# A change to a kernel

A Trainium2 kernel in raw Bass. Each change is traced through the code before it is run; then its result is given, and at the end why.

## The inputs

From the reference program:

~~~python
D_MODEL = 1024
BATCH = 1
SEQ = 512
DEPTH = 1
DEC_BATCH = 8
DEC_SEQ = 1
PAST_LEN = 2048
PAGE_SIZE = 128
N_META = 16
GLA_HEADS = 4
GLA_DK = 64
GLA_DV = 128
GLA_LOWRANK = 16
GLA_GATE_TAU = 16.0
GLA_CHUNK = 64
SWA_HEADS = 8
SWA_KV_HEADS = 2
SWA_HEAD_DIM = 64
SWA_GROUP = SWA_HEADS // SWA_KV_HEADS
WINDOW = 128
SWA_BLOCK = 128
NUM_BUCKETS = 32
MAX_DISTANCE = 128
N_EXPERTS = 32
TOP_K = 4
D_FF = 1024
SWIGLU_ALPHA = 1.702
SWIGLU_LIMIT = 7.0
MOE_BLOCK = 128
RMS_EPS = 1e-6
GLA_QK = GLA_HEADS * GLA_DK
GLA_V = GLA_HEADS * GLA_DV
SWA_Q = SWA_HEADS * SWA_HEAD_DIM
SWA_KV = SWA_KV_HEADS * SWA_HEAD_DIM
MIX_WIDTH = GLA_V + SWA_Q
IN_SIZES = (GLA_QK, GLA_QK, GLA_V, GLA_V, GLA_LOWRANK, SWA_Q, SWA_KV, SWA_KV)
D_IN = GLA_QK * 2 + GLA_V * 2 + GLA_LOWRANK + SWA_Q + SWA_KV * 2
kernel_name = "hymba_gla_swa_sink_moe_step"
_drawn_inputs = setup_inputs
def setup_inputs(seed: int = 0) -> dict:
    key = jax.random.key(seed)
    ks = iter(jax.random.split(key, 32))
    f32 = jnp.float32
    def nrm(shape, scale=1.0):
        return jax.random.normal(next(ks), shape, f32) * scale
    def gain(shape):
        return 1.0 + nrm(shape, 0.1)
    return {
        "x_prompt": nrm((BATCH, SEQ, D_MODEL)),
        "x_sample": nrm((DEC_BATCH, DEC_SEQ, D_MODEL)),
        "state_gla": nrm((DEPTH, DEC_BATCH, GLA_HEADS, GLA_DK, GLA_DV)),
        "cache_swa_k": nrm((DEPTH, DEC_BATCH, WINDOW, SWA_KV_HEADS, SWA_HEAD_DIM)),
        "cache_swa_v": nrm((DEPTH, DEC_BATCH, WINDOW, SWA_KV_HEADS, SWA_HEAD_DIM)),
        "meta_tokens": nrm((N_META, D_MODEL)),
        "rel_bias_table": nrm((NUM_BUCKETS, SWA_HEADS), 0.5),
        "g_mix": gain((DEPTH, D_MODEL)),
        "w_in": nrm((DEPTH, D_MODEL, D_IN), D_MODEL ** -0.5),
        "w_a_up": nrm((DEPTH, GLA_LOWRANK, GLA_QK), GLA_LOWRANK ** -0.5),
        "b_a": nrm((DEPTH, GLA_QK), 0.1),
        "g_gla_out": gain((DEPTH, GLA_DV)),
        "g_swa_out": gain((DEPTH, SWA_Q)),
        "attn_sinks": nrm((DEPTH, SWA_HEADS), 0.5),
        "w_out": nrm((DEPTH, MIX_WIDTH, D_MODEL), MIX_WIDTH ** -0.5),
        "g_ffn": gain((DEPTH, D_MODEL)),
        "w_router": nrm((DEPTH, D_MODEL, N_EXPERTS), D_MODEL ** -0.5),
        "b_router": nrm((DEPTH, N_EXPERTS), 0.01),
        "w_up": nrm((DEPTH, N_EXPERTS, D_MODEL, 2 * D_FF), D_MODEL ** -0.5),
        "b_up": nrm((DEPTH, N_EXPERTS, 2 * D_FF), 0.01),
        "w_down": nrm((DEPTH, N_EXPERTS, D_FF, D_MODEL), D_FF ** -0.5),
        "b_down": nrm((DEPTH, N_EXPERTS, D_MODEL), 0.01),
        "g_final": gain((D_MODEL,)),
    }
def setup_inputs(seed=0):
    import zlib
    import numpy as np
    out = dict(_drawn_inputs(seed))
    spreads = {}
    factors = {'attn_sinks': 8.0, 'b_up': 8.0, 'b_down': 8.0}
    for name, (base, spread) in spreads.items():
        noise = np.random.default_rng([zlib.crc32(name.encode()), seed]).standard_normal(out[name].shape)
        drawn = base * np.exp(spread * noise) if base else spread * noise
        out[name] = jnp.asarray(drawn.astype(out[name].dtype))
    for name, factor in factors.items():
        out[name] = (out[name] * factor).astype(out[name].dtype)
    return out
~~~

## The kernel

This version passes the check below. Parts that the changes do not touch are left out, as marked.

~~~python
import math
from contextlib import ExitStack
import concourse.bass as bass
from concourse import mybir
F32 = mybir.dt.float32
F32R = mybir.dt.float32r
BF16 = mybir.dt.bfloat16
I32 = mybir.dt.int32
U32 = mybir.dt.uint32
ALU = mybir.AluOpType
ACT = mybir.ActivationFunctionType
AX = mybir.AxisListType.X
P = 128
D = 1024
KT = D // P
SEQ, META, NS = 512, 16, 8
SMALL = META + NS
PT = SEQ // P
NTILE = PT + 1
T = SMALL + SEQ
HALF = T // 2
TOK = SEQ + NS
GH, DK, DV, LOWRANK, CHUNK = 4, 64, 128, 16, 64
QH, KVH, HD, WIN = 8, 2, 64, 128
NE, TOPK, FF = 32, 4, 1024
# ... lines 26 to 35 left out
SUB = 64
MAXBLK = NE + TOK * TOPK // SUB
BLKS = MAXBLK + 3
EXTRA = (TOK - 1) // SUB
FAR = 65536.0
UNIT = 2048
UPU, DNU = 8, 4
UPB = UPU + DNU
HF = D // 2
SQRT_HD = HD ** -0.5
NVEC = 2 * KT + 2
SLOT = [9, 11, 10, 5, 6, 0, 1, 2, 3, 4, 7, 8]
def moe_layer(nc, x_prompt, x_sample, state_gla, cache_k, cache_v, meta, bias_tab, g_mix, w_in, w_a_up, b_a,
# ... lines 49 to 57 left out
    with ExitStack() as ctx:
        def sem(name):
            return ctx.enter_context(nc.semaphore(name))
        base = (nc.sbuf_base + 31) // 32 * 32
        room = (nc.sbuf_usable_end - base) // 32 * 32
        ctx.enter_context(nc.sbuf_tensor("arena", [P, (room - 64) // 4], F32))
        class Region:
            def __init__(self, start, end):
                self.at, self.end = start, end
            def __call__(self, name, shape, dt=F32):
                n = math.prod(shape[1:]) * (2 if dt == BF16 else 4)
                t = nc.alloc_sbuf_tensor_at(name, list(shape), dt, offset=base + self.at)
                self.at += (n + 31) // 32 * 32
                assert self.at <= self.end, (name, self.at, self.end)
                return t
        RAW0, SPL0 = 0, UPB * UNIT * 4
        WORK0 = SPL0 + 8 * UNIT * 4
        KEEP0 = WORK0 + 9 * D * 4
        END = room - 64
# ... lines 77 to 93 stand in the diff
        far_half = keep("far_half", [P, 1])
        row_idx = keep("row_idx", [P, 1], I32)
        out_idx = keep("out_idx", [P, 1], I32)
        out_idx_all = keep("out_idx_all", [P, BLKS], I32)
        R = Region(RAW0, SPL0)
        raw = R("raw", [P, UPB, UNIT])
        R = Region(SPL0, SPL0 + KT * T * 4)
# ... lines 101 to 108 left out
        R = Region(SPL0 + KT * T * 4, WORK0 - 4 * D)
# ... lines 110 to 131 left out
        R = Region(RAW0, SPL0)
# ... lines 133 to 139 left out
        R = Region(SPL0, KEEP0)
# ... lines 141 to 151 left out
        B = Region(gla0 + 3 * 2 * T * 4, R.at)
        skew_src = B("skew_src", [P, QH, 3 * P])
        ks_rows = R("ks_rows", [P, NTILE, 2, P])
        gv0 = R.at
        v_gate = R("v_gate", [P, NTILE, 2, GH * DV])
# ... lines 157 to 163 stand in the diff
        gaT = R("gaT", [P, T])
        m_keep = R("m_keep", [P, NTILE, NE], BF16)
        vecT = R("vecT", [P, NVEC])
# ... lines 167 to 175 left out
        before = R("before", [P, P], BF16)
        ones_b = R("ones_b", [P, P], BF16)
# ... lines 178 to 241 left out
        zT = nc.alloc_sbuf_tensor_at("zT", [P, 2, T], F32, offset=base + gla0 + 6 * 2 * T * 4)
        z_l = nc.alloc_sbuf_tensor_at("z_l", [P, 2, T], F32, offset=base + gla0 + 3 * 2 * T * 4)
        scan_keep = nc.alloc_sbuf_tensor_at("scan_keep", [P, T], F32, offset=base + gla0 + 4 * 2 * T * 4)
# ... lines 245 to 256 stand in the diff
        colp_psum, colp_copied = sem("colp_psum"), sem("colp_copied")
        rowp_psum, gv_copied, sig_made, sv_copied, gate_made = (
            sem("rowp_psum"), sem("gv_copied"), sem("sig_made"), sem("sv_copied"), sem("gate_made"))
        soft_ready, decay_ready, exps_ready, gla_ready = sem("soft_ready"), sem("decay_ready"), sem("exps_ready"), sem("gla_ready")
        rowsT_psum, rowsT_copied, kv_psum, state_made = sem("rowsT_psum"), sem("rowsT_copied"), sem("kv_psum"), sem("state_made")
        a_psum, a_masked, o_psum, o_copied = sem("a_psum"), sem("a_masked"), sem("o_psum"), sem("o_copied")
        diags_made, outer_psum, s_state_made = sem("diags_made"), sem("outer_psum"), sem("s_state_made")
        ksT_psum, ksT_copied, s_score_psum, s_shifted, s_exp, s_probs = (
            sem("ksT_psum"), sem("ksT_copied"), sem("s_score_psum"), sem("s_shifted"), sem("s_exp"), sem("s_probs"))
        s_pT_psum, s_pT_copied, s_pv_psum, s_o_copied = sem("s_pT_psum"), sem("s_pT_copied"), sem("s_pv_psum"), sem("s_o_copied")
        score_psum, max_ready, exp_done, pT_psum, pT_copied, pv_psum, pv_copied = (
            sem("score_psum"), sem("max_ready"), sem("exp_done"), sem("pT_psum"), sem("pT_copied"), sem("pv_psum"), sem("pv_copied"))
        m_var, m_root, mix_ready, mixT_psum, mixT_ready, out_psum, small_made = (
            sem("m_var"), sem("m_root"), sem("mix_ready"), sem("mixT_psum"), sem("mixT_ready"), sem("out_psum"), sem("small_made"))
        x2_var, x2_root, h2_ready, h2_stored = sem("x2_var"), sem("x2_root"), sem("h2_ready"), sem("h2_stored")
        h2T_psum, h2T_ready, part_psum, part_copied, lg_psum, top_ready, gate_exp, routed = (
            sem("h2T_psum"), sem("h2T_ready"), sem("part_psum"), sem("part_copied"), sem("lg_psum"), sem("top_ready"), sem("gate_exp"), sem("routed"))
        pos_psum, over_made, over_psum, table_made = sem("pos_psum"), sem("over_made"), sem("over_psum"), sem("table_made")
# ... lines 275 to 289 stand in the diff
        t_loaded, t_diags, t_pairs = [sem(f"t_loaded{t}") for t in range(NTILE)], sem("t_diags"), sem("t_pairs")
        t_rest_loaded, T_REST = ld_x, 32
        ld_gfinal, t_summed, t_root, t_y, t_stored = sem("ld_gfinal"), sem("t_summed"), sem("t_root"), sem("t_y"), sem("t_stored")
        dve_own, act_own, pool_own = sem("dve_own"), sem("act_own"), sem("pool_own")
        def bc(ap, axis, shape):
            return ap.unsqueeze(axis).to_broadcast(list(shape))
        def head(h):
            return slice(DK * (h % 2), DK * (h % 2) + DK), h // 2
        COLP = ([("ga", w_a_cols, 0), ("sk", w_a_cols, SK - GA), ("z0", None, 0), ("z1", None, P)]
# ... lines 299 to 307 left out
        class Own:
            def __init__(self, eng, s, start=0):
                self.eng, self.s, self.start, self.n = eng, s, start, 0
            def step(self, ins):
                ins.then_inc(self.s, 1)
                self.n += 1
                return ins
            def settle(self):
                self.eng.wait_ge(self.s, self.start + self.n)
# ... lines 317 to 323 stand in the diff
        def block_count(e):
            return e.value_load(NB_ROW, min_val=NE, max_val=MAXBLK)
        def scattered_blocks(e):
            return e.value_load(blk_row[0:1, 2 * BLKS + 1:2 * BLKS + 2], min_val=NE - 1, max_val=MAXBLK - 1)
        def sent_blocks(e):
            return e.value_load(blk_row[0:1, 2 * BLKS + 2:2 * BLKS + 3], min_val=NE - 2, max_val=MAXBLK - 2)
        def expert(e, b):
            if isinstance(b, int) and b == 0:
                return 0
            at = slice(b, b + 1) if isinstance(b, int) else bass.ds(b, 1)
            return e.value_load(blk_row[0:1, at], min_val=0, max_val=NE - 1)
        def is_new(e, b):
            at = slice(BLKS + b, BLKS + b + 1) if isinstance(b, int) else bass.ds(b + BLKS, 1)
            return e.value_load(blk_row[0:1, at], min_val=0, max_val=1)
        def column(b):
            return slice(b, b + 1) if isinstance(b, int) else bass.ds(b, 1)
# ... lines 340 to 345 stand in the diff
            own = Own(pool, pool_own)
            made = Own(pool, consts)
            pool.memset(ident[:], 0.0).then_inc(pool_own, 1)
# ... lines 349 to 353 left out
            made.do(pool.affine_select(out=ident[:], in_=ident[:], compare_op=ALU.not_equal, fill=1.0, base=0,
                               pattern=[[-1, P]], channel_multiplier=1))
            pool.memset(w_a_sb[:], 0.0).then_inc(w_a_cleared, 1)
            pool.memset(b_col[:], 0.0).then_inc(w_a_cleared, 1)
            pool.memset(skew_src[:, :, 0:P], MASKED).then_inc(flanks, 1)
            pool.memset(skew_src[:, :, 2 * P:3 * P], MASKED).then_inc(flanks, 1)
            made.do(pool.affine_select(out=before[:], in_=before[:], compare_op=ALU.is_gt, fill=0.0, base=0,
                               pattern=[[1, P]], channel_multiplier=-1))
            own.do(pool.affine_select(out=same_chunk[:], in_=same_chunk[:], compare_op=ALU.is_ge, fill=0.0, base=0,
                                      pattern=[[1, P]], channel_multiplier=-1))
            made.do(pool.memset(same_chunk[0:CHUNK, CHUNK:P], 0.0))
            made.do(pool.affine_select(out=row_ok[:], in_=row_ok[:], compare_op=ALU.is_ge, fill=0.0, base=-META,
                               pattern=[[0, 1]], channel_multiplier=1))
            made.do(pool.memset(ones_b[:], 1.0))
            made.do(pool.memset(ones_f[:], 1.0))
            made.do(pool.iota(slots_row[:], pattern=[[1, P]], base=0, channel_multiplier=0,
# ... lines 370 to 379 stand in the diff
                first = SEQ - META if t == 0 else P * (t - 1)
                made.do(pool.iota(slot_cols[:, t, 0:1], pattern=[[0, 1]], base=0, channel_multiplier=2,
                          allow_small_or_imprecise_dtypes=True))
                made.do(pool.memset(slot_cols[:, t, 1:2], 2.0 * first))
                made.do(pool.iota(slot_cols[:, t, 4:5], pattern=[[0, 1]], base=0, channel_multiplier=2 * TOPK,
                          allow_small_or_imprecise_dtypes=True))
                made.do(pool.memset(slot_cols[:, t, 5:6], 2.0 * TOPK * first))
            made.do(pool.memset(slot_cols[:, :, 2:4], 0.0))
            made.do(pool.memset(slot_cols[:, :, 2:3], -FAR))
            made.do(pool.memset(slot_cols[:, :, 7:8], -FAR))
            made.do(pool.memset(slot_rank[:], 0.0))
# ... lines 391 to 397 stand in the diff
            pool.memset(scan_keep[:, META:SMALL], 0.0).then_inc(scan_set, 1)
            pool.memset(scan_keep[:, SMALL:T:CHUNK], 0.0).then_inc(scan_set, 1)
            pool.wait_ge(rowp_psum, NROWP)
            made.do(pool.memset(zeros[:], 0.0))
# ... lines 402 to 405 left out
            pool.sem_inc(y_free, 1)
# ... lines 407 to 409 left out
            def gather(b):
# ... lines 411 to 418 left out
                pool.sem_inc(rows_asked, 1)
# ... lines 420 to 422 left out
            def scatter(b, out_idx, y_rows):
                pool.wait_ge(y_ready, b + 2)
# ... lines 425 to 434 left out
            nb = block_count(pool)
# ... lines 436 to 438 left out
            last = scattered_blocks(pool)
            with pool.Fori(2, last) as b:
                gather(b + 2)
                pool.wait_ge(scattered, 16 * b - 16)
                pool.sem_inc(y_free, 1)
                scatter(b - 1, out_idx, y_rows)
            last = scattered_blocks(pool)
# ... lines 446 to 448 left out
            pool.sem_inc(y_free, 1)
        @block.sync
        def _(sp):
            def load_up(e, j, cond):
                src = w_up[0, column(e)].rearrange("a (p c) n -> c p (a n)", c=UPU)[j]
                if cond is None:
                    sp.dma_start(raw[:, SLOT[j], :], src).then_inc(landed[j], 16)
                else:
                    sp.sem_inc(weights_asked, 1)
                    sp.dma_start(raw[:, SLOT[j], :], src, cond=cond).then_inc(landed[j], 16)
            def load_down(e, j, cond):
                src = w_down[0, column(e)].rearrange("a (p c r) n -> c p (a r n)", c=DNU, r=2)[j]
                if cond is None:
                    sp.dma_start(raw[:, SLOT[UPU + j], :], src).then_inc(landed[UPU + j], 16)
                else:
                    sp.sem_inc(weights_asked, 1)
                    sp.dma_start(raw[:, SLOT[UPU + j], :], src, cond=cond).then_inc(landed[UPU + j], 16)
            sp.dma_start(x_sb[0:META, 0, :], meta).then_inc(ld_x[0], 16)
            sp.dma_start(x_sb[META:SMALL, 0, :], x_sample.rearrange("b s d -> (b s) d")).then_inc(ld_x[0], 16)
            for i in range(PT):
# ... lines 469 to 477 stand in the diff
                for j0, j1 in ((0, WIN - 16), (WIN - 16, WIN - 1)):
                    sp.dma_start(dst[j0:j1, :, :], src[0, :, j0 + 1:j1 + 1].rearrange("b j g d -> j b (g d)")).then_inc(ld_sample, 16)
# ... lines 480 to 541 left out
            nb = block_count(sp)
# ... lines 543 to 580 left out
            for t, (n, first_row, token) in enumerate(parts):
                dst = y_s.rearrange("b s d -> (b s) d") if t == 0 else y_p[0, token:token + n, :]
# ... lines 583 to 586 left out
        def _(act):
            own = Own(act, act_own)
            with nc.allow_non_contiguous_dma(reason="columns of small tables"):
                act.dma_start(tab_sb[:], bias_tab).then_inc(ld_tables, 16)
                act.dma_start(hot_sb[:], bucket_hot).then_inc(ld_tables, 16)
                act.dma_start(vec_rows[0:KT, :], g_mix[0].rearrange("(k p) -> k p", p=P)).then_inc(ld_gmix, 16)
                act.dma_start(vec_rows[KT:KT + GH, :], g_gla[0:1, :].to_broadcast([GH, P])).then_inc(ld_gmix, 16)
                act.dma_start(vec_rows[KT + GH:2 * KT, :], g_swa[0].rearrange("(k p) -> k p", p=P)).then_inc(ld_gmix, 16)
                act.dma_start(vec_rows[2 * KT:NVEC, :], b_a[0].rearrange("(k p) -> k p", p=P)).then_inc(ld_gmix, 16)
# ... lines 596 to 606 left out
            act.sem_inc(skew_filled, 1)
            act.wait_ge(w_a_cleared, 2)
            with nc.allow_non_contiguous_dma(reason="columns of small tables"):
                for i in range(4):
                    act.dma_start(w_a_sb[32 * i:32 * i + LOWRANK, :], w_a_up[0]).then_inc(ld_small, 16)
                act.dma_start(b_col[0:NE, :], b_router[0].rearrange("(p a) -> p a", a=1)).then_inc(ld_small, 16)
                act.dma_start(sink_col[:], sinks[0].rearrange("(p a) -> p a", a=1)).then_inc(ld_small, 16)
# ... lines 614 to 619 stand in the diff
                half = slice(HALF * (n % 2), HALF * (n % 2) + HALF)
                src = ps[:, n % 4, 0:HALF]
# ... lines 622 to 629 left out
                dst, func, kw = {
# ... lines 631 to 636 left out
                act.activation(dst, src, func, **kw).then_inc(colp_copied, 1)
# ... lines 638 to 643 left out
            act.activation(z_l[:], z_l[:], ACT.Ln, bias=1.0).then_inc(soft_ready, 1)
# ... lines 645 to 650 left out
            def roots(t):
                r = rows[t]
# ... lines 653 to 659 stand in the diff
                own.step(act.activation(gate[0:SMALL, 0, half], ps[QUAD[2 + i], 4, 0:256], ACT.Copy))
            own.step(act.activation(sv[0:SMALL, 0, :], ps[0:SMALL, 5, 0:P], ACT.Copy))
            for i in range(2):
                half = slice(GH * DV // 2 * i, GH * DV // 2 * (i + 1))
                own.step(act.activation(sig_small[:, half], ps[QUAD[2 + i], 4, 0:256], ACT.Sigmoid))
            own.settle()
            act.sem_inc(gv_copied, 1)
            act.sem_inc(sig_made, 1)
            act.sem_inc(sv_copied, 1)
# ... lines 669 to 719 left out
            def finish(t):
# ... lines 721 to 726 left out
                act.wait_ge(ld_small, LOADED_SMALL)
                act.activation(lg_parts[:, 0:r], ps[:, 7, 0:r], ACT.Identity, bias=b_col[:]).then_inc(part_copied, 1)
# ... lines 729 to 731 left out
            for t in range(NTILE):
# ... lines 733 to 740 left out
                    move_pT(t + 1)
                if t < PT:
# ... lines 743 to 748 stand in the diff
                act.activation(x_hold[:], x_rows[:], ACT.Copy).then_inc(x_held, 1)
            def sigmoid(b):
                act.wait_ge(g_ready, b + 1)
                act.activation(act_s[:], act_g[:], ACT.Sigmoid, scale=ALPHA).then_inc(sigm_ready, 1)
            def y_out(b):
                act.wait_ge(dn_used, DNU * b + 3 * DNU)
                act.wait_ge(y_free, b + 1)
# ... lines 756 to 761 stand in the diff
                        act.activation(dst[SUB * h:SUB * h + SUB, 4 * a:4 * a + 4], turned(a, h), ACT.Copy).then_inc(xT_ready, 4)
            act.sem_inc(x_held, 1)
            sigmoid(0)
            hold(2)
# ... lines 766 to 772 stand in the diff
            act.activation(t_hitT_ahead[:, 0:4, :], ps[:, 3, :].rearrange("p (t q) -> p t q", t=4), ACT.Copy).then_inc(hitT_copied, 1)
            act.activation(t_hitT_ahead[:, 4, :], ps[:, 4, 0:P], ACT.Copy).then_inc(hitT_copied, 1)
# ... lines 775 to 777 left out
            act.wait_ge(hitT_psum, 3)
            act.activation(t_hitT[:, 0:4, :], ps[:, 3, :].rearrange("p (t q) -> p t q", t=4), ACT.Copy).then_inc(hitT_copied, 1)
            act.activation(t_hitT[:, 4, :], ps[:, 4, 0:P], ACT.Copy).then_inc(hitT_copied, 1)
            act.activation(small_hitT[:], ps[:, 4, P:P + SMALL], ACT.Copy).then_inc(hitT_copied, 1)
            act.wait_ge(dn_used, DNU * nb + 2 * DNU)
            act.activation(y_last[:], ps[:, 2, :], ACT.Copy).then_inc(hitT_copied, 1)
            for t in range(NTILE):
# ... lines 785 to 787 left out
                act.activation(t_stat[0:r, t, 1:2], t_stat[0:r, t, 0:1], ACT.Sqrt, scale=1.0 / D, bias=t_eps[0:r, :]).then_inc(t_root, 1)
        @block.vector
        def _(dve):
            own = Own(dve, dve_own)
            step, settle, do = own.step, own.settle, own.do
            junk = v_gate[:, NTILE - 1].rearrange("p a n -> p (a n)")
            def x_variance(t):
# ... lines 795 to 799 left out
                dve.sem_inc(x_var, 1)
# ... lines 801 to 816 left out
            dve.wait_ge(vec_psum, 1)
            do(dve.tensor_copy(vecT[:], ps[:, 3, 0:NVEC]))
            dve.sem_inc(vec_ready, 1)
# ... lines 820 to 823 left out
            x_inverse(3)
            take_hT(1)
# ... lines 826 to 840 stand in the diff
            for r in range(2):
                step(dve.tensor_tensor_scan(decay[:, r, :], scan_keep[:], z_l[:, r, :], 0.0, ALU.mult, ALU.add))
            settle()
            for r in range(2):
                step(dve.tensor_tensor(ks[:, r, 0:META], decay[:, r, META - 1:META].to_broadcast([P, META]),
# ... lines 846 to 851 left out
            dve.sem_inc(decay_ready, 1)
# ... lines 853 to 857 left out
            dve.sem_inc(gla_ready, 1)
# ... lines 859 to 863 left out
            dve.wait_ge(consts, NCONST)
# ... lines 865 to 887 left out
            def take_states(p):
                dve.wait_ge(kv_psum, p + 1)
                for c in ((0,) if p == 0 else (2 * p - 1, 2 * p)):
                    src = ps[:, state_bank(c), 0:256].rearrange("p (r v) -> p r v", r=2)
# ... lines 892 to 902 left out
            for b in range(NS):
                dve.wait_ge(outer_psum, b // 2 + 1)
                for r in range(2):
                    src = ps[:, b // 2, 256 * (b % 2) + P * r:256 * (b % 2) + P * r + P]
# ... lines 907 to 931 left out
            def take_gla(t):
                r = rows[t]
                bank = 2 if t else 0
                dst = mix if t else mix_small
# ... lines 936 to 971 left out
            def gla_variance(t):
                r = rows[t]
                scratch = a_gla[0:r].rearrange("p h q -> p (h q)") if t else var_small[:]
                src = mix if t else mix_small
# ... lines 976 to 978 left out
            def variances(t):
                r = rows[t]
                scratch = a_gla[0:r].rearrange("p h q -> p (h q)") if t else var_small[:]
                src = mix if t else mix_small
# ... lines 983 to 1094 left out
            def compare(at):
                everywhere = [P, NTILE, 2, SUB]
                dve.tensor_tensor(hit[:], slots_row[:, 1:SUB + 1].unsqueeze(1).unsqueeze(1).to_broadcast(everywhere),
                                  at.unsqueeze(3).to_broadcast(everywhere),
                                  ALU.is_equal).then_inc(hit_ready, 1)
# ... lines 1100 to 1109 left out
            def indices(o, b):
                dve.wait_ge(list_psum, b + 1)
                if not (isinstance(b, int) and b == 0):
                    dve.wait_ge(gathered, 16 * b)
                o.do(dve.tensor_reduce(found[:], ps[:, 5, 0:8].rearrange("p (a c) -> p a c", a=2), AX, ALU.add))
# ... lines 1115 to 1131 stand in the diff
            all_many = rank_many[:, NE - 1:NE]
            step(dve.tensor_scalar(blk_count[:], blk_count[:], 1.0, None, ALU.add))
            step(dve.tensor_scalar(weight[:, 0:1], all_many, -1.0, NE + 1.0, ALU.mult, ALU.add))
# ... lines 1135 to 1148 left out
            dve.sem_inc(order_made, 1)
# ... lines 1150 to 1159 left out
            settle()
            do(dve.tensor_reduce(blk_cols[:, 0:3], one_hot[:, 0:3, :], AX, ALU.add))
            do(dve.tensor_scalar(blk_cols[:, 2:3], blk_cols[:, 2:3], pidx[:], -float(SUB), ALU.subtract, ALU.mult))
            for i in range(3):
                step(dve.tensor_scalar(blk_diag[:, i, :], ident[0:BLKS, 0:BLKS], blk_cols[0:BLKS, i:i + 1], None, ALU.mult))
# ... lines 1165 to 1171 stand in the diff
            for i in (1, 2):
                step(dve.tensor_scalar(blk_row[0:1, 2 * BLKS + i:2 * BLKS + i + 1], blk_cols[0:1, 3:4], -float(i), None, ALU.add))
            settle()
            dve.sem_inc(table_made, 1)
            dve.sem_inc(mixer_left, 1)
            dve.wait_ge(mixer_left, 4)
            dve.wait_ge(slots_cleared, CLEARED)
# ... lines 1179 to 1187 stand in the diff
                dve.tensor_scalar(act_l[:], ps[:, 1, :], LIMIT, -LIMIT, ALU.min, ALU.max).then_inc(up_read, 1)
            def swiglu(o, b):
                dve.wait_ge(up_read, b + 1)
# ... lines 1191 to 1200 left out
            def turn_x(b, part):
                early = 6
                first, last = ((0, early), (early, UPU))[part]
                dve.wait_ge(x_held, b)
                dve.wait_ge(up_used, UPU * b + (last - UPU))
# ... lines 1206 to 1211 left out
            def gate_hits(o, b):
# ... lines 1213 to 1218 left out
                o.step(dve.tensor_tensor(t_hit[:], slots_row[:, 1:SUB + 1].unsqueeze(1).unsqueeze(1).to_broadcast([P, NTILE, 2, SUB]),
                                         t_shift[:].unsqueeze(2).unsqueeze(2).to_broadcast([P, NTILE, 2, SUB]), ALU.is_equal))
                o.do(dve.tensor_tensor(t_rank[:], t_rank[:], gates[:], ALU.mult))
                o.do(dve.tensor_reduce(t_gate[:], t_rank[:], AX, ALU.add))
                dve.tensor_tensor(t_hit[:], t_hit[:], t_gate[:].unsqueeze(2).unsqueeze(2).to_broadcast([P, NTILE, 2, SUB]),
                                  ALU.mult).then_inc(hits_made, 1)
# ... lines 1225 to 1236 stand in the diff
            swiglu(own, 0)
            before_loop = own.n
            last = scattered_blocks(dve)
            with dve.Fori(1, last) as b:
                STEPS = 5
# ... lines 1242 to 1265 stand in the diff
            dve.wait_ge(aT_ready, 8 * last)
# ... lines 1267 to 1280 stand in the diff
            def last_norm(t):
                r = rows[t]
                dve.wait_ge(t_root, t + 1)
# ... lines 1284 to 1296 left out
            def add_products(t):
# ... lines 1298 to 1301 left out
                dve.sem_inc(t_summed, 1)
# ... lines 1303 to 1317 left out
        def _(pe):
            mm = nc.tensor.matmul
# ... lines 1320 to 1340 left out
            def column_product(n):
                name, w, c0 = COLP[n // 2]
# ... lines 1343 to 1420 left out
            for b in range(NS):
                for h in range(GH):
                    part, pair = head(h)
                    at = 256 * (b % 2) + DV * pair
# ... lines 1425 to 1468 left out
            def score(t):
# ... lines 1470 to 1476 left out
                for h in (0, 4, 1, 5, 2, 6, 3, 7):
# ... lines 1478 to 1480 left out
                    dst = ps[:, h // 2, 256 * (h % 2):256 * (h % 2) + 256]
# ... lines 1482 to 1497 left out
            def gla(t):
# ... lines 1499 to 1504 left out
                for pair in range(2):
                    for h in (2 * pair, 2 * pair + 1):
                        mm(ps[:, 2 + h % 2, o_at(h)], a_gla[:, h, :], gv[:, t, DV * h:DV * h + DV], start=True, stop=False,
                           skip_group_check=True)
# ... lines 1509 to 1514 left out
            def attend(t):
                def turn(g):
                    for part in range(2):
                        q = 4 * (t - 1) + 2 * g + part
                        c0, n = (P - META, META) if t == 1 and part == 0 else (P * part, P)
# ... lines 1520 to 1524 left out
                def weigh(g):
                    pe.wait_ge(pT_copied, 4 * (t - 1) + 2 * g + 2)
                    n = META if t == 1 else P
                    for i in range(4):
                        dst = ps[:, g, P * i:P * i + P]
# ... lines 1530 to 1541 left out
            def mix_out(t):
                r = rows[t]
                src = mix if t else mix_small
# ... lines 1545 to 1619 left out
            for t in range(NTILE + 1):
                dst = ps[:, 0, NE * t:NE * t + NE]
                for i in range(t):
                    ins = mm(dst, ones_b[:], m_keep[:, i, :], start=(i == 0), stop=(i == NTILE - 1))
# ... lines 1624 to 1634 stand in the diff
                    for c in range(4):
# ... lines 1636 to 1647 stand in the diff
                pe.wait_ge(over_made, 1)
                mm(ps[:, 1, 0:3 * BLKS], ones_f[:], blk_diag[:].rearrange("p a b -> p (a b)"), start=True, stop=True).then_inc(over_psum, 1)
            def up_unit(b, j, rows_in, banks):
                pe.wait_ge(landed[j], 16 * b + 16)
                for bank in range(2):
# ... lines 1653 to 1683 stand in the diff
                    for r in range(2):
# ... lines 1685 to 1698 stand in the diff
                    r = rows[t]
                    ins = pe.transpose(ps[:, 3 + t // 4, P * (t % 4):P * (t % 4) + r], t_hit[0:r, t].rearrange("p a s -> p (a s)"),
                                       ident[0:r, 0:r])
                ins.then_inc(hitT_psum, 1)
# ... lines 1703 to 1705 left out
            pe.sem_inc(dn_used, 2 * DNU)
            table()
            first_up()
            pe.wait_ge(table_made, 1)
            nb = block_count(pe)
            with pe.Fori(1, nb) as b:
                up(b)
                down(b - 1, aT)
            def rows_ahead(t):
                r = rows[t]
# ... lines 1716 to 1722 stand in the diff
                r = rows[t]
                pe.wait_ge(t_rest_loaded[t], T_REST)
                for n in range(2):
                    for k in range(2):
                        ins = mm(ps[0:r, pair_bank(t) + n, :], t_diag[0:r, t, k, 0:r], slot_pair(t, 1)[0:r, k, 512 * n:512 * n + 512],
# ... lines 1728 to 1743 left out
            pe.wait_ge(hitT_copied, 6)
            rows_ahead(1)
            pe.wait_ge(t_diags, 2 * (NTILE - FIRST_SHARED))
            pe.wait_ge(hitT_copied, 7)
# ... lines 1748 to 1789 left out
~~~

## The check

Each version is built for the chip and then run in the instruction-level simulator with its race detector on. The run must end, and the outputs must be finite and agree with the reference within bounds. A version can fail by a data race, a semaphore race, a deadlock, NaN or inf, wrong values, a read of memory that it has not written, or a refusal by the build. The simulator fills memory that was never written with NaN and refuses most reads of bytes that still belong to an earlier tile.

## Change 1, to the kernel above

~~~diff
--- before.py
+++ after.py
@@ -77,17 +77,14 @@
         keep = Region(KEEP0, END)
         ident = keep("ident", [P, P])
         slots_row = keep("slots_row", [P, P])
-        bias_parts = keep("bias_parts", [P, 3 * D], BF16)
+        up_rows = keep("up_rows", [P, 2, HF])
+        down_rows = keep("down_rows", [P, HF])
         pos_table = keep("pos_table", [P, NTILE, NE])
         slot_rank = keep("slot_rank", [P, NTILE, NE], BF16)
         gates = keep("gates", [P, NTILE, TOPK])
-        blk_expert = keep("blk_expert", [P, BLKS])
         blk_start = keep("blk_start", [P, BLKS])
         blk_row = keep("blk_row", [1, 2 * BLKS + 3], I32)
-        expert_of_row = keep("expert_of_row", [P, 1])
         hit = keep("hit", [P, NTILE, 2, SUB], BF16)
-        sel_up = keep("sel_up", [P, SUB], BF16)
-        sel_dn = keep("sel_dn", [P, SUB], BF16)
         shifted = keep("shifted", [P, NTILE])
         slot_cols = keep("slot_cols", [P, NTILE, 8], BF16)
         found = keep("found", [P, 2])
@@ -157,7 +154,6 @@
         gv, gate = v_gate[:, :, 0, :], v_gate[:, :, 1, :]
         t_x2 = [v_gate[:, t].rearrange("p a n -> p (a n)") for t in range(NTILE)]
         assert gv0 > WORK0 - 4 * D
-        b_stage = Region(gv0, R.at)("b_stage", [3 * NE, 3 * D])
         sv = R("sv", [P, NTILE, KVH * HD])
         states = R("states", [P, NS, 2, DV])
         w_a_sb = R("w_a_sb", [P, GH * DK])
@@ -245,12 +241,12 @@
         ps = ctx.enter_context(nc.psum_tensor("ps", [P, 8, 512], F32))
         ld_x = [sem(f"ld_x{t}") for t in range(NTILE)]
         ld_win = [sem(f"ld_win_{c}") for c in "abcd"]
-        ld_tables, ld_gmix, ld_small, ld_biases = sem("ld_tables"), sem("ld_gmix"), sem("ld_small"), sem("ld_biases")
+        ld_tables, ld_gmix, ld_small = sem("ld_tables"), sem("ld_gmix"), sem("ld_small")
         ld_wout, ld_sample, ld_new_rows, ld_attn = sem("ld_wout"), sem("ld_sample"), sem("ld_new_rows"), sem("ld_attn")
         ld_xr, skew_written, skew_read, o_moved = sem("ld_xr"), sem("skew_written"), sem("skew_read"), sem("o_moved")
         outputs, caches_stored, small_out = sem("outputs"), sem("caches_stored"), sem("small_out")
         vec_psum, vec_ready, w_a_cleared = sem("vec_psum"), sem("vec_ready"), sem("w_a_cleared")
-        consts, flanks, parts_made, scan_set = sem("consts"), sem("flanks"), sem("parts_made"), sem("scan_set")
+        consts, flanks, scan_set = sem("consts"), sem("flanks"), sem("scan_set")
         x_var, x_root, x_rstd, hn_ready = sem("x_var"), sem("x_root"), sem("x_rstd"), sem("hn_ready")
         hT_psum, hT_ready = sem("hT_psum"), sem("hT_ready")
         skew_psum, skew_filled = sem("skew_psum"), sem("skew_filled")
@@ -275,15 +271,16 @@
         order_made, order_psum = sem("order_made"), sem("order_psum")
         mixer_left = sem("mixer_left")
         slots_cleared, CLEARED = ld_tables, 3 * 16
-        hits_made, hitT_psum, hitT_copied = parts_made, vec_psum, vec_ready
+        hits_made, hitT_psum, hitT_copied = sem("hits_made"), vec_psum, vec_ready
         landed = [sem(f"landed{j}") for j in range(UPB)]
         rows_asked, weights_asked = sem("rows_asked"), sem("weights_asked")
         up_used, dn_used = sem("up_used"), sem("dn_used")
         hit_ready, list_psum, idx_ready, gathered = sem("hit_ready"), sem("list_psum"), sem("idx_ready"), sem("gathered")
         out_idx_ready, y_free, x_held = sem("out_idx_ready"), sem("y_free"), sem("x_held")
         xT_ready, x0_psum = sem("xT_ready"), sem("x0_psum")
-        sel_up_ready, sel_dn_ready, up_bias_done, dn_bias_done = (
-            sem("sel_up_ready"), sem("sel_dn_ready"), sem("up_bias_done"), sem("dn_bias_done"))
+        ld_up_rows, ld_down_rows = sem("ld_up_rows"), sem("ld_down_rows")
+        rows_seen, banks_written, up_seeded, down_seeded = (
+            sem("rows_seen"), sem("banks_written"), sem("up_seeded"), sem("down_seeded"))
         g_ready, up_read, sigm_ready, a_ready = sem("g_ready"), sem("up_read"), sem("sigm_ready"), sem("a_ready")
         aT_ready = sem("aT_ready")
         y_ready, scattered = sem("y_ready"), sem("scattered")
@@ -317,7 +314,7 @@
             def do(self, ins):
                 self.step(ins)
                 self.settle()
-        NCONST = 20 + 4 * NTILE
+        NCONST = 16 + 4 * NTILE
         def pair_bank(t):
             return (0, 4, 6, 2, 0)[t]
         NB_ROW = blk_row[0:1, 2 * BLKS:2 * BLKS + 1]
@@ -340,6 +337,7 @@
         FIRST_BANKS, TURN_BANKS = (7, 4), (3, 6)
         def turned(a, h):
             return ps[0:SUB, TURN_BANKS[a], :].rearrange("p (c h s) -> p h c s", c=4, h=2)[:, h]
+        ROWS_LANDED = 2 * 16
         block = ctx.enter_context(nc.Block())
         @block.gpsimd
         def _(pool):
@@ -370,10 +368,6 @@
                       allow_small_or_imprecise_dtypes=True))
             made.do(pool.iota(pidx[:], pattern=[[0, 1]], base=0, channel_multiplier=1,
                       allow_small_or_imprecise_dtypes=True))
-            for j in range(3):
-                made.do(pool.iota(expert_of_row[NE * j:NE * j + NE, :], pattern=[[0, 1]], base=0, channel_multiplier=1,
-                          allow_small_or_imprecise_dtypes=True))
-            made.do(pool.memset(expert_of_row[3 * NE:P, :], -1.0))
             made.do(pool.memset(m_keep[:], 0.0))
             assert made.n == NCONST - 4 * NTILE - 7
             for t in range(NTILE):
@@ -391,7 +385,8 @@
             made.do(pool.memset(far_half[0:SUB, :], FAR))
             made.do(pool.memset(far_half[SUB:P, :], FAR + 1.0))
             made.do(pool.memset(gates[:], 0.0))
-            own.do(pool.memset(bias_parts[3 * NE:P, :], 0.0))
+            pool.memset(up_rows[:], 0.0).then_inc(w_a_cleared, 1)
+            pool.memset(down_rows[:], 0.0).then_inc(w_a_cleared, 1)
             pool.wait_ge(skew_written, 16)
             own.do(pool.memset(scan_keep[:], 1.0))
             pool.memset(scan_keep[:, 0:1], 0.0).then_inc(scan_set, 1)
@@ -469,9 +464,6 @@
                 sp.dma_start(x_sb[:, 1 + i, :], x_prompt[0, P * i:P * i + P, :]).then_inc(ld_x[1 + i], 16)
             for c, (dst, c0, c1) in enumerate(((w_a_cols, GA, SV), (w_b_cols, 0, GV), (w_c_cols, GV, GA), (w_d_cols, SV, DIN))):
                 sp.dma_start(dst[:], w_in[0, :, c0:c1].rearrange("(k p) n -> p k n", p=P)).then_inc(ld_win[c], 16)
-            for j in range(3):
-                sp.dma_start(b_stage[NE * j:NE * j + NE, 0:2 * FF], b_up[0]).then_inc(ld_biases, 16)
-                sp.dma_start(b_stage[NE * j:NE * j + NE, 2 * FF:3 * FF], b_down[0]).then_inc(ld_biases, 16)
             sp.dma_start(states[:], state_gla[0].rearrange("b (r h) k v -> (h k) b r v", h=2)).then_inc(ld_sample, 16)
             sp.wait_ge(hT_psum, 2 * NTILE)
             for src, dst in ((cache_k, k_s), (cache_v, v_s)):
@@ -614,6 +606,10 @@
                 act.dma_start(sink_bc[:], sinks[0:1, :].to_broadcast([P, QH])).then_inc(ld_small, 16)
             act.wait_ge(flanks, 2)
             act.dma_start(skew_dram, skew_src[:, :, :]).then_inc(skew_written, 16)
+            act.wait_ge(w_a_cleared, 4)
+            for d in range(2):
+                act.dma_start(up_rows[32 * d:P:2 * 32], b_up[0, 0:1].rearrange("e (a i n) -> i (e a) n", a=2, i=2)).then_inc(ld_up_rows, 16)
+                act.dma_start(down_rows[32 * d:P:2 * 32], b_down[0, 0:1].rearrange("e (i n) -> i (e n)", i=2)).then_inc(ld_down_rows, 16)
             act.wait_ge(vec_ready, 1)
             def copy_colp(n):
                 name = COLP[n // 2][0]
@@ -653,7 +649,6 @@
                 act.wait_ge(m_var, t + 1)
                 act.activation(norm[0:r, 8:13], norm[0:r, 0:5], ACT.Sqrt).then_inc(m_root, 1)
             act.wait_ge(rowp_psum, 2)
-            act.wait_ge(parts_made, 1)
             for i in range(2):
                 half = slice(GH * DV // 2 * i, GH * DV // 2 * (i + 1))
                 own.step(act.activation(gv[0:SMALL, 0, half], ps[QUAD[i], 4, 0:256], ACT.Copy))
@@ -743,6 +738,18 @@
                     roots(t + 1)
                 finish(t)
             act.drain().then_inc(mixer_left, 1)
+            def load_up_rows(b):
+                if not (isinstance(b, int) and b == 0):
+                    act.wait_ge(up_seeded, b)
+                src = b_up[0, column(expert(act, b))].rearrange("e (a i n) -> i (e a) n", a=2, i=2)
+                for d in range(2):
+                    act.dma_start(up_rows[32 * d:P:2 * 32], src).then_inc(ld_up_rows, 16)
+            def load_down_rows(b):
+                if not (isinstance(b, int) and b == 0):
+                    act.wait_ge(down_seeded, b)
+                src = b_down[0, column(expert(act, b))].rearrange("e (i n) -> i (e n)", i=2)
+                for d in range(2):
+                    act.dma_start(down_rows[32 * d:P:2 * 32], src).then_inc(ld_down_rows, 16)
             def hold(b):
                 act.wait_ge(gathered, 16 * b + 16)
                 act.wait_ge(xT_ready, 16 * b)
@@ -756,6 +763,9 @@
                 act.activation(y_rows[:], ps[:, 2, :], ACT.Copy).then_inc(y_ready, 1)
             act.sem_inc(y_ready, 1)
             for b, dst in ((0, xT_first), (1, xT)):
+                if b:
+                    act.wait_ge(table_made, 1)
+                    load_up_rows(1)
                 for a in range(2):
                     act.wait_ge(x0_psum, 2 * b + a + 1)
                     for h in range(2):
@@ -766,7 +776,9 @@
             act.wait_ge(table_made, 1)
             nb = block_count(act)
             with act.Fori(1, nb) as b:
+                load_up_rows(b + 1)
                 sigmoid(b)
+                load_down_rows(b)
                 hold(b + 2)
                 y_out(b - 1)
             act.wait_ge(hitT_psum, 2)
@@ -826,15 +838,6 @@
             x_inverse(4)
             for t in range(2, NTILE):
                 take_hT(t)
-            dve.wait_ge(ld_biases, 6 * 16)
-            do(dve.tensor_copy(bias_parts[0:3 * NE, :], b_stage[:]))
-            do(dve.tensor_tensor(b_stage[:], b_stage[:], bias_parts[0:3 * NE, :], ALU.subtract))
-            for j in (1, 2):
-                step(dve.tensor_copy(bias_parts[NE * j:NE * j + NE, :], b_stage[NE * j:NE * j + NE, :]))
-            settle()
-            two = slice(2 * NE, 3 * NE)
-            do(dve.tensor_tensor(b_stage[two, :], b_stage[two, :], bias_parts[two, :], ALU.subtract))
-            dve.tensor_copy(bias_parts[two, :], b_stage[two, :]).then_inc(parts_made, 1)
             dve.wait_ge(soft_ready, 1)
             do(dve.scalar_tensor_tensor(z_l[:], zT[:], 0.0, z_l[:], ALU.min, ALU.subtract))
             dve.wait_ge(scan_set, 3)
@@ -1115,17 +1118,29 @@
                 dve.tensor_scalar(row_idx[:], found[:, 0:1], far_half[:], None, ALU.add).then_inc(idx_ready, 1)
                 o.step(dve.tensor_scalar(out_idx_all[:, column(b)], found[:, 1:2], far_half[:], None, ALU.add))
                 o.settle()
+            FIRST_LANE = [0] * 32
+            def seed_up(b, banks):
+                dve.wait_ge(ld_up_rows, ROWS_LANDED * b + ROWS_LANDED)
+                dve.sem_inc(rows_seen, 1)
+                dve.stream_shuffle(ps[:, banks[0], :], up_rows[:, 0], FIRST_LANE)
+                dve.stream_shuffle(ps[:, banks[1], :], up_rows[:, 1], FIRST_LANE).then_inc(up_seeded, 1)
+            def seed_down(b):
+                dve.wait_ge(ld_down_rows, ROWS_LANDED * b + ROWS_LANDED)
+                dve.wait_ge(y_ready, b + 1)
+                dve.sem_inc(rows_seen, 1)
+                dve.stream_shuffle(ps[:, 2, :], down_rows[:], FIRST_LANE).then_inc(down_seeded, 1)
             dve.wait_ge(pos_psum, 1)
             do(dve.scalar_tensor_tensor(pos_table[:], ps[:, 0, 0:NTILE * NE].rearrange("p (t e) -> p t e", t=NTILE), 1.0,
                                         m_keep[:], ALU.add, ALU.mult))
             find_first(own)
-            dve.tensor_scalar(sel_up[:], expert_of_row[:].to_broadcast([P, SUB]), 0.0, None, ALU.is_equal).then_inc(sel_up_ready, 1)
             count = ps[:, 0, NTILE * NE:(NTILE + 1) * NE]
             for m in range(EXTRA):
                 step(dve.tensor_scalar(over[:, m, :], count, float(SUB * (m + 1)), None, ALU.is_gt))
             step(dve.memset(one_hot[:, 0, :], 1.0))
             settle()
             indices(own, 0)
+            dve.wait_ge(banks_written, 1)
+            seed_up(0, FIRST_BANKS)
             many = over[:, 0, :]
             step(dve.tensor_reduce(blk_count[:], over[:].rearrange("p m e -> p e m"), AX, ALU.add))
             do(dve.tensor_tensor_scan(rank_many[:], one_hot[:, 0, :], many, 0.0, ALU.mult, ALU.add))
@@ -1165,7 +1180,6 @@
             settle()
             dve.sem_inc(over_made, 1)
             dve.wait_ge(over_psum, 1)
-            step(dve.tensor_copy(blk_expert[:], ps[:, 1, 0:BLKS]))
             step(dve.tensor_copy(blk_start[:], ps[:, 1, 2 * BLKS:3 * BLKS]))
             step(dve.tensor_copy(blk_row[0:1, 0:2 * BLKS], ps[0:1, 1, 0:2 * BLKS]))
             step(dve.tensor_copy(blk_row[0:1, 2 * BLKS:2 * BLKS + 1], blk_cols[0:1, 3:4]))
@@ -1179,9 +1193,6 @@
             def pick_outputs(b):
                 dve.wait_ge(y_free, b + 1)
                 dve.tensor_copy(out_idx[:], out_idx_all[:, column(b)]).then_inc(out_idx_ready, 1)
-            def select(dst, b, s):
-                dve.tensor_tensor(dst[:], expert_of_row[:].to_broadcast([P, SUB]), blk_expert[:, column(b)].to_broadcast([P, SUB]),
-                                  ALU.is_equal).then_inc(s, 1)
             def clamp(b):
                 dve.wait_ge(up_used, UPU * b + UPU)
                 dve.tensor_scalar(act_g[:], ps[:, 0, :], LIMIT, None, ALU.min).then_inc(g_ready, 1)
@@ -1225,12 +1236,11 @@
             find_slots(own, 1)
             indices(own, 1)
             find_slots(own, 2)
-            dve.wait_ge(up_bias_done, 1)
-            select(sel_up, 1, sel_up_ready)
-            select(sel_dn, 0, sel_dn_ready)
             dve.sem_inc(up_read, 1)
             indices(own, 2)
             find_slots(own, 3)
+            dve.wait_ge(banks_written, 2)
+            seed_up(1, (0, 1))
             dve.wait_ge(up_used, UPU)
             dve.tensor_scalar(act_g[:], ps[:, FIRST_BANKS[0], :], LIMIT, None, ALU.min).then_inc(g_ready, 1)
             own.do(dve.tensor_scalar(act_l[:], ps[:, FIRST_BANKS[1], :], LIMIT, -LIMIT, ALU.min, ALU.max))
@@ -1242,24 +1252,24 @@
                 o = Own(dve, dve_own, b * STEPS + (before_loop - STEPS))
                 dve.wait_ge(dn_used, DNU * b + DNU)
                 turn_a(b - 1, aT)
+                seed_down(b - 1)
                 indices(o, b + 2)
-                dve.wait_ge(up_bias_done, b + 1)
-                select(sel_up, b + 1, sel_up_ready)
                 find_slots(o, b + 3)
                 turn_x(b + 1, 0)
                 dve.wait_ge(aT_ready, 8 * b)
                 clamp(b)
+                dve.wait_ge(up_read, b + 1)
+                seed_up(b + 1, (0, 1))
                 turn_x(b + 1, 1)
                 swiglu(o, b)
                 pick_outputs(b - 1)
-                dve.wait_ge(dn_bias_done, b)
-                select(sel_dn, b, sel_dn_ready)
                 assert o.n == STEPS, o.n
             last = scattered_blocks(dve)
             nb = block_count(dve)
             own = Own(dve, dve_own, last * STEPS + (before_loop - STEPS))
             dve.wait_ge(dn_used, DNU * last + DNU)
             turn_a(last - 1, aT)
+            seed_down(last - 1)
             dve.sem_inc(xT_ready, 16)
             indices(own, last + 2)
             gate_hits(own, last - 1)
@@ -1267,14 +1277,13 @@
             clamp(last)
             swiglu(own, last)
             pick_outputs(last - 1)
-            dve.wait_ge(dn_bias_done, last)
-            select(sel_dn, last, sel_dn_ready)
             step, do, settle = own.step, own.do, own.settle
             turn_a(nb - 1, aT_last)
             dve.tensor_tensor(small_hit[0:SMALL].rearrange("p (c s k) -> p c s k", s=NS, k=TOPK),
                               ident[0:SMALL, META:SMALL].unsqueeze(1).unsqueeze(3).to_broadcast([SMALL, 4, NS, TOPK]),
                               gates[0:SMALL, 0, :].unsqueeze(1).unsqueeze(1).to_broadcast([SMALL, 4, NS, TOPK]),
                               ALU.mult).then_inc(small_made, 1)
+            seed_down(last)
             dve.wait_ge(hitT_psum, 2)
             gate_hits(own, nb - 1)
             do(dve.memset(t_eps[:], EPS))
@@ -1624,11 +1633,11 @@
                 if t < NTILE:
                     ins = mm(dst, before[:], m_keep[:, t, :], start=(t == 0), stop=True)
             ins.then_inc(pos_psum, 1)
-            def bias(bank, c0, sel):
-                for i in range(2):
-                    ins = mm(ps[SUB * i:SUB * i + SUB, bank, :], sel[:], bias_parts[:, c0 + HF * i:c0 + HF * i + HF], start=True,
-                             stop=False)
-                return ins
+            def mark_written(banks):
+                everywhere = ones_b[:].unsqueeze(1).to_broadcast([P, HF // P, P])
+                for bank in banks:
+                    ins = mm(ps[:, bank, :], ones_b[:], everywhere, start=True, stop=True)
+                ins.then_inc(banks_written, 1)
             def turn_rows(b):
                 pe.wait_ge(gathered, 16 * b + 16)
                 for a in range(2):
@@ -1636,12 +1645,10 @@
                         ins = pe.transpose(ps[0:SUB, TURN_BANKS[a], P * c:P * c + P], x_rows[:, 4 * a + c:HF:UPU], ident[:])
                     ins.then_inc(x0_psum, 1)
             find(0)
+            mark_written(FIRST_BANKS)
             keep_busy(3)
             pe.wait_ge(order_made, 1)
             mm(ps[:, 2, 0:NE], ones_f[0:NE, :], blocks_ahead[:], start=True, stop=True).then_inc(order_psum, 1)
-            pe.wait_ge(sel_up_ready, 1)
-            bias(FIRST_BANKS[0], 0, sel_up)
-            bias(FIRST_BANKS[1], FF, sel_up).then_inc(up_bias_done, 1)
             turn_rows(0)
             pe.drain().then_inc(mixer_left, 1)
             def table():
@@ -1653,31 +1660,31 @@
                     for i in range(2):
                         c = FF * bank + HF * i
                         ins = mm(ps[SUB * i:SUB * i + SUB, banks[bank], :], rows_in[:, j, :],
-                                 raw[:, SLOT[j], c:c + HF], start=False, stop=(j == UPU - 1))
+                                 raw[:, SLOT[j], c:c + HF], start=False, stop=(j == UPU - 1), skip_group_check=True)
                 ins.then_inc(up_used, 1)
             def first_up():
                 for j in range(UPU):
+                    if j == 0:
+                        pe.wait_ge(up_seeded, 1)
                     if j in (0, 4):
                         pe.wait_ge(xT_ready, 8 + 2 * j)
+                    if j == 5:
+                        pe.wait_ge(table_made, 1)
+                        mark_written((0, 1, 2))
                     if j == 7:
                         turn_rows(1)
                     up_unit(0, j, xT_first, FIRST_BANKS)
                     if j in (2, 4):
                         find(j // 2)
             def up(b):
-                pe.wait_ge(sel_up_ready, b + 1)
-                pe.wait_ge(up_read, b)
-                bias(0, 0, sel_up)
-                bias(1, FF, sel_up).then_inc(up_bias_done, 1)
+                pe.wait_ge(up_seeded, b + 1)
                 pe.wait_ge(xT_ready, 16 * b + 16)
                 for j in range(UPU):
                     up_unit(b, j, xT, (0, 1))
                     if j == 3:
                         find(b + 2)
             def down(b, aT, at_last=False):
-                pe.wait_ge(sel_dn_ready, b + 1)
-                pe.wait_ge(y_ready, b + 1)
-                bias(2, 2 * FF, sel_dn).then_inc(dn_bias_done, 1)
+                pe.wait_ge(down_seeded, b + 1)
                 pe.wait_ge(aT_ready, 8 * b + 8)
                 for j in range(DNU):
                     pe.wait_ge(landed[UPU + j], 16 * b + 16)
@@ -1685,14 +1692,14 @@
                         for i in range(2):
                             ins = mm(ps[SUB * i:SUB * i + SUB, 2, :], aT[:, j, r, :],
                                      raw[:, SLOT[UPU + j], D * r + HF * i:D * r + HF * i + HF], start=False,
-                                     stop=(j == DNU - 1 and r == 1))
+                                     stop=(j == DNU - 1 and r == 1), skip_group_check=True)
                     ins.then_inc(dn_used, 1)
                     if at_last and j == 1:
                         rows_ahead(0)
                         rows_ahead(2)
                     if at_last and j == 2:
                         turn_small()
-                        turn_hits(3)
+                        turn_hits(2)
             def turn_hits(told):
                 pe.wait_ge(hits_made, told)
                 for t in range(NTILE):
@@ -1716,7 +1723,7 @@
                 for n in range(2):
                     half = slice(SUB * n, SUB * n + SUB)
                     mm(ps[0:r, pair_bank(t) + n, :], t_hitT_ahead[half, t, 0:r], y_rows[half, :], start=True, stop=False)
-            turn_hits(2)
+            turn_hits(1)
             pe.wait_ge(hitT_copied, 3)
             down(nb - 1, aT_last, True)
             def rest_slots(t):
~~~

### Trace

1. The diff in order.
   - SBUF: `bias_parts`, `blk_expert`, `expert_of_row`, `sel_up`, `sel_dn` and `b_stage` leave; `up_rows` [P,2,512] and `down_rows` [P,512] F32 enter.
   - Semaphores: `ld_biases`, `parts_made` and the four select/bias ones leave; `hits_made` gets its own; `ld_up_rows`, `ld_down_rows`, `rows_seen`, `banks_written`, `up_seeded`, `down_seeded` enter. `NCONST` goes from 20 to 16 plus 4*NTILE.
   - Pool: four constants leave; two memsets now increment `w_a_cleared`.
   - SP: the bias loads leave.
   - ACT: first row loads, `load_up_rows`, `load_down_rows`; one `parts_made` wait leaves.
   - DVE: the bias split leaves; `seed_up` and `seed_down` replace `select`.
   - PE: `mark_written` on banks 7, 4 and then 0, 1, 2 replaces `bias`; up and down wait on seeds; the `turn_hits` targets drop by one.

2. Space and counts. Added bytes per partition are 4096+2048 = 6144; `bias_parts` gave back 3072*2 = 6144, and the small tiles add to that, so `keep` shrinks. Three iotas and one memset leave `made`, which is exactly the 4 taken from `NCONST`; the assertion still balances.

3. Do the row loads give the right layout? `up_rows[32 * d:P:2 * 32]` is partitions 0, 64 for d=0 and 32, 96 for d=1. The source `i (e a) n` is [2,2,512], with i choosing the half. Lane 0 of quadrants 0 and 1 holds i=0, and of quadrants 2 and 3 holds i=1. The shuffle with thirty-two zeros copies lane 0 through each quadrant, so partitions 0-63 get half 0 and 64-127 half 1. PE writes `ps[SUB * i:SUB * i + SUB, banks[bank], :]` from column `FF * bank + HF * i`; the halves agree. `down_rows` agrees likewise. The output is fp32, a dtype that VectorE may write to PSUM.

4. Are the other 31 lanes read unwritten? Pool zeroes both tiles, and ACT does `act.wait_ge(w_a_cleared, 4)` before the first DMA. Pool reaches these memsets before its own `skew_written` wait, and ACT has issued that DMA before waiting, so no cycle forms. The older wait for 2 is met by the first two memsets: the later two stand behind them on the same in-order queue.

5. Does PE add to the seed, or overwrite it? The Trainium skill's PSUM page says that VectorE writes leave the written-bits alone and that a matmul without the first flag adds where the bit is set. `mark_written` writes 4*128 = 512 columns on 128 partitions with `start=True`, so every bit in each bank is set. It increments `banks_written`, and DVE waits for 1 before banks 7, 4 and for 2 before banks 0, 1. All up and down matmuls use `start=False`. Bank 2 is first seeded after the wait for 2. In the loop the printed PE writes to banks 0, 1, 2 never use `start=True`; `rows_ahead(0)` takes banks 0, 1 only inside the last down, after the last up. `turn_rows` uses 3, 6, and `indices` reads its products from bank 5. The bits persist.

6. Are the marked banks idle? Bank 0 (`count`), bank 2 (order) and bank 1 (table) are read by DVE before `table_made`, which PE awaits at j==5. Banks 7 and 4 are marked after the position products, which need all routing. `keep_busy(3)` now runs after the mark; its destination is in omitted lines, so no printed line settles whether it avoids 4 and 7.

7. Startup cycle? DVE: `indices(own, 0)` after `find(0)`, then `seed_up(0)` after the mark, then `order_made`. PE waits `order_made`, then `over_made`, then `up_seeded` 1. ACT fills `xT_first`, then waits `table_made`. PE reaches j==5 after `find(1)` and `find(2)`, so `indices(own, 1)` and `indices(own, 2)` run, and `seed_up(1)` follows mark 2. The chain ends.

8. Loop, b=1. DVE waits `dn_used` 8 (given by PE's increment), `seed_down(0)` waits `ld_down_rows` 32 and `y_ready` 1 (the bare increment). `clamp(1)` lifts `up_read` from 1 to 2; `seed_up(2)` waits 2 and `ld_up_rows` 96. ACT's trip 1 issues row load 2 after `up_seeded` 2, given in the prologue. PE `up(1)` waits 2, `down(0)` waits 1. All met.
   Middle, b=10: `seed_down(9)` needs `y_ready` 10, given by `y_out(8)` in ACT's trip 9. That needs `y_free` 9, from Pool's trip 9, whose gather needs `indices(11)` of DVE's trip 9. Every dependence in this chain leads to a trip before `b=10`.

9. Last trips. DVE's loop stops before last = nb-1, and its final `seed_up` is block last. After it, `seed_down(last - 1)` needs 32*last, and loads 0 to last-1 exist. `seed_down(last)` needs ACT's load in trip last, which follows `sigmoid(last)`, fed by `clamp(last)` earlier on DVE. `y_ready` last+1 comes from `y_out(last-1)`, after `down(last-1)`. PE's final down then gets `down_seeded` nb.
   ACT also loads rows for block nb, unused. Its wait `up_seeded` nb is met. The expert entry at index nb comes from omitted table lines; the bounds of `value_load` declare 0 to 31.

10. Can a DMA overwrite rows being shuffled, or can semaphore counts mix? Loads for block b wait `up_seeded` b, raised by the second shuffle; the first precedes it in DVE's FIFO. The two DMAs of one block share a semaphore, but DVE waits for the full 32 and the next pair starts only after that. The DMA page's warning about partial counts is met.

11. PSUM conflicts in the loop. `seed_up(b+1)` writes banks 0, 1 after `clamp(b)` completes, while PE is in bank 2. `seed_down` writes bank 2 after `dn_used` and `y_ready` end both PE's writes and ACT's read. No shared bank.

12. Removed waits. The `parts_made` wait on ACT guarded `b_stage` over `v_gate`; `b_stage` is gone. `junk` is v_gate's last tile, while these ACT writes are tile 0. `hits_made` now counts from 0: `gate_hits(last-1)` gives 1, `gate_hits(nb-1)` gives 2, matching `turn_hits(1)` and `turn_hits(2)`. DVE's wait on `hitT_psum` 2 comes after the final seed and is served by `turn_hits(1)`, which precedes the last down.

13. No fault follows from the printed lines. The riskiest new access is PE accumulating onto the DVE seed, closed by `mark_written` with `banks_written` and `up_seeded`/`down_seeded`. Residual doubt lies in the omitted destination of `keep_busy` and the expert entry past the last block. The forecast is a pass.

Verdict before the run: it passes the check (chance of passing: 77 in 100).

### Result

The version failed with a semaphore race.

~~~text
SemaphoreRace: The program ends on core 0 but no engine of the core is ordered after these semaphore increments. Wait for each on core 0 before the program ends (a plain Pool drain also waits for Pool's own DMAs):
  semaphore $228 ld_up_rows: Activation (I-1383) (incremented it to 1488), Activation (I-1384) (incremented it to 1504)
~~~

## Trying a fix

The message says that Activation raises `ld_up_rows` to 1488 and 1504 and that no engine is ordered after those increments at the end. `load_up_rows` adds 32 per block, so 1504 is 47 pairs. The startup lines load blocks 0 and 1, and `load_up_rows(b + 1)` in `act.Fori(1, nb)` loads 2 to nb: nb + 1 pairs, so nb is 46. The last `seed_up` is for block nb - 1 and waits for 32 * nb = 1472. The pair for block nb, brought by that added loop line, is never waited for. `ld_down_rows` ends at 32 * nb, which `seed_down(last)` awaits. A repair needs one wait for the full count. ACT can make it after its loop, where `nb` is still used, leaving the load schedule untouched.

~~~diff
--- before.py
+++ after.py
@@ -793,4 +793,5 @@
             act.activation(small_hitT[:], ps[:, 4, P:P + SMALL], ACT.Copy).then_inc(hitT_copied, 1)
             act.wait_ge(dn_used, DNU * nb + 2 * DNU)
+            act.wait_ge(ld_up_rows, ROWS_LANDED * nb + ROWS_LANDED)
             act.activation(y_last[:], ps[:, 2, :], ACT.Copy).then_inc(hitT_copied, 1)
             for t in range(NTILE):
~~~

The new wait is for 32 * 46 + 32 = 1504, the exact final count, so both named increments come before it. ACT has issued both DMAs before it gets there and they depend on nothing later, so no cycle arises. No space or other count changes. The other new semaphores that carry data have a wait for their last value. What remains is a fault that this one hid, such as wrong values from a seed that PE overwrites through a left-out line. Chance of passing: 88 in 100.

The patched version passed the check.

The pass confirms that the surplus increments were left unordered; the patched version was not run on a chip. The wait is real order: ACT reaches the end only after both DMAs have landed, so it cures the fault. It keeps the useless load for block nb, and the copy into `y_last` now stands behind it. Skipping `load_up_rows(b + 1)` in the last trip would remove the load instead.

## Why change 1 failed

The rule comes from the message: before the program ends, some engine of the core must be ordered after each DMA's increments, whether or not its data is read. Before the change the biases came in six loads at the start, and DVE's `dve.wait_ge(ld_biases, 6 * 16)` asked for their full total; no bias load ran in the loop. Whether a DMA still in flight at the program's end would harm a chip run was not tested.

The trace in hindsight. Step 9 went wrong. It found the very load, "ACT also loads rows for block nb, unused", and then tested only the wait in front of it (`up_seeded` nb) and the table index. It treated an unused load as harmless and never asked which engine waits for its completion.

Step 9 itself names `last` as the final block seeded. Setting the wait of that `seed_up` beside the total after ACT's final trip would have shown one pair of DMAs left over for any nb.

Step 10 checked that pairs on this semaphore do not mix, which holds, but it stopped short of the final pair. Step 13 therefore wrongly concluded that no fault follows, and placed its doubt in `keep_busy` and the expert entry instead of this load.

To carry over. When a loop prefetches one block ahead with a DMA, compare the semaphore's final total with the highest value any engine waits for; an unused last load still needs a wait, or for one of Pool's own DMAs a plain Pool drain, before the program ends under this checker.
